# A change to a kernel

A Trainium2 kernel in raw Bass. Each change is traced through the code before it is run; then its result is given, and at the end why.

## The inputs

From the reference program:

~~~python
D_MODEL = 2048
BATCH = 1
SEQ = 256
DEPTH = 2
HG_WIDTH = D_MODEL // 4
MLA_WIDTH = D_MODEL // 2
RW_WIDTH = D_MODEL // 4
MIX_WIDTH = HG_WIDTH + MLA_WIDTH + RW_WIDTH
HG_HEAD_DIM = 128
HG_HEADS = HG_WIDTH // HG_HEAD_DIM
HG_CHUNK = 64
MLA_NOPE = 128
MLA_ROPE = 64
MLA_V = 128
MLA_HEADS = MLA_WIDTH // MLA_V
MLA_Q_RANK = 512
MLA_KV_RANK = 256
MLA_QK_DIM = MLA_NOPE + MLA_ROPE
ROPE_THETA = 10000.0
Q_BLOCK = 128
MASK_VALUE = -1e30
RW_HEAD = 64
RW_HEADS = RW_WIDTH // RW_HEAD
RW_W_RANK = 64
RW_A_RANK = 64
RW_V_RANK = 32
RW_G_RANK = 128
RW_GN_EPS = 64e-5
RW_SIZES = (RW_WIDTH, RW_WIDTH, RW_WIDTH, RW_W_RANK, RW_A_RANK, RW_G_RANK)
RW_IN = sum(RW_SIZES)
IN_SIZES = (HG_WIDTH, HG_WIDTH, HG_WIDTH, HG_WIDTH, MLA_Q_RANK, MLA_KV_RANK, MLA_ROPE, RW_IN)
IN_WIDTH = sum(IN_SIZES)
D_FF = ((8 * D_MODEL + 3 * 256 - 1) // (3 * 256)) * 256
RMS_EPS = 1e-6
kernel_name = "hymba_style_hgrn2_mla_rwkv7_hybrid"
~~~

The reference program's inputs, by name, type and shape:

~~~text
x: float32 [1, 256, 2048]
positions: int32 [1, 256]
attn_norm: float32 [2, 2048]
w_in: float32 [2, 2048, 4672]
hg_lower_bounds: float32 [2, 512]
hg_out_norm: float32 [2, 128]
mla_q_a_norm: float32 [2, 512]
mla_w_qb: float32 [2, 512, 1536]
mla_kv_a_norm: float32 [2, 256]
mla_w_kvb: float32 [2, 256, 2048]
mla_q_norm: float32 [2, 192]
mla_k_norm: float32 [2, 192]
rw_mu: float32 [2, 1792]
rw_w0: float32 [2, 512]
rw_w2: float32 [2, 64, 512]
rw_a0: float32 [2, 512]
rw_a2: float32 [2, 64, 512]
rw_g2: float32 [2, 128, 512]
rw_v0: float32 [1, 512]
rw_v1: float32 [1, 512, 32]
rw_v2: float32 [1, 32, 512]
rw_k_k: float32 [2, 512]
rw_k_a: float32 [2, 512]
rw_r_k: float32 [2, 8, 64]
rw_ln_w: float32 [2, 512]
rw_ln_b: float32 [2, 512]
w_o: float32 [2, 2048, 2048]
ffn_norm: float32 [2, 2048]
w_gate_up: float32 [2, 2048, 11264]
w_down: float32 [2, 5632, 2048]
~~~

## The kernel

This version passes the check below. Parts that the changes do not touch are left out, as marked.

~~~python
from contextlib import ExitStack
import numpy as np
import concourse.bass as bass
from concourse import mybir
F32 = mybir.dt.float32
F32R = mybir.dt.float32r
U32 = mybir.dt.uint32
I32 = mybir.dt.int32
ALU = mybir.AluOpType
ACT = mybir.ActivationFunctionType
AX = mybir.AxisListType
P = 128
D = 2048
SEQ = 256
TT = SEQ // P
DEPTH = 2
KT = D // P
CH = 512
# ... lines 19 to 21 left out
ROPE = 64
# ... lines 23 to 27 left out
RW_F = RW_IN // P
# ... lines 29 to 37 left out
IN_CHUNKS = [(c * CH, CH) for c in range(5)] + [(2560, 320)] + [(2880 + c * CH, CH) for c in range(3)] + [(4416, 256)]
# ... lines 39 to 41 left out
N_IN = len(IN_CHUNKS) * 4
# ... lines 43 to 47 left out
FFN_AT = N_IN + N_PLAIN + N_O
assert N_IN % 4 == N_PLAIN % 4 == N_O % 4 == N_FFN % 4 == 0
PARAM_COLS = dict(hg_lb=4, q_a=4, kv_a=2, gq=1, gk=1, mu=14, w0=4, a0=4, v0=4, k_k=4, k_a=4, r_k=4, ln_w=4, ln_b=4)
CONST_COLS = dict(ident=128, hg_masks=8 * 128, attn=384, reset=1024, ones2=128, idst=64, strict_lo=64,
                  strict_up=64, incl_up=64, pair_lo=64, pair_up=64, lev_lo=5 * 64, inv_freq=32)
LORA_COLS = dict(wa=512, g2=512, v1=128, v2=512)
WO_ORDER = [(0, 0), (0, 1), (0, 2), (1, 0), (0, 3)] + [(1, j) for j in (1, 2, 3)] + [(c, j) for c in (2, 3) for j in range(4)]
MIX_KEPT = [1, 2, 3, 0]
HG_LEVELS = [0, 64, 32, 16, 8, 4, 2, 1]
RW_LEVELS = [2, 4, 8, 16, 32]
# ... lines 58 to 67 stand in the diff
    at, out = 0, {}
    for name, n in cols.items():
        out[name] = (at, at + n)
        at += n
# ... lines 72 to 75 left out
def build(nc, stream, x_in, positions, params, consts, lora, gains, rows, out):
    with ExitStack() as ctx:
# ... lines 78 to 84 left out
        gain = sb("gain", [P, D])
# ... lines 86 to 90 left out
        derived = sb("derived", [P, DEPTH, 12 + RW_F])
# ... lines 92 to 106 left out
        arena = sb("arena", [P, ARENA])
# ... lines 108 to 117 left out
        RING_END = 16384
# ... lines 119 to 121 left out
        blocks = gain[:, 0:2 * CH]
        moved = gain[:, 2 * CH:4 * CH]
        bounce = nc.dram_tensor("bounce", (P, 2 * CH), F32).ap()
        p_rw = at(RING_END, RW_F, TT, P)
        p_mla = at(RING_END + 3584, TT, 832)
        p_hg = at(RING_END + 5248, TT, 2048)
        HG_AT = RING_END + 5248 + 4096
        ring_gain = gain[:, :].rearrange("p (n h t) -> p n h t", n=2, h=4)
# ... lines 130 to 133 left out
        hg_e = [ring_gain[:, 0], ring_gain[:, 1], at(HG_AT + 3072, 4, SEQ), at(RING_END + 5248 + 2048, 4, SEQ)]
        hg_kend, hg_qbeg, hg_logf = hg_e[0], hg_e[1], hg_e[2]
        hg_diag = at(RING_END + 5248, 8, P)
        hg_gate = p_hg[:, :, 1536:2048]
        hg_k128 = at(HG_AT + 4096, 4, P)
        hg_cross = hg_k128
# ... lines 140 to 145 stand in the diff
        qaT = at(MB + 5632, 4, SEQ)
        kvaT = at(RING_END + 4608, 2, SEQ)
        mla_sq = at(MB + 512, 3072)
# ... lines 149 to 153 left out
        probsT = at(RINGS, MLA_H, 384)
        rT = at(RINGS + 7168, 4, SEQ)
        rkT = at(RING_END + 13952, SEQ)
# ... lines 157 to 164 stand in the diff
        rw_b = at(1024, 4, SEQ)
        rw_a = at(3072, 4, SEQ)
        rw_kk = at(RING_END + 3584, 4, SEQ)
# ... lines 168 to 173 left out
        v_st = gain[:, 0:1024].rearrange("p (n i) -> p n i", i=RC)
# ... lines 175 to 193 left out
        psum = ctx.enter_context(nc.psum_tensor("psum", [P, 8, CH], F32))
        def bank(b, n=1):
            return psum[:, b:b + n, :].rearrange("p a b -> p (a b)")
        def C(name):
            return con[:, CON[name][0]:CON[name][1]]
        ident = C("ident")
# ... lines 200 to 203 left out
        def par_of(l, name):
            return par[:, l, PAR[name][0]:PAR[name][1]]
# ... lines 206 to 221 left out
        def S(name):
            if name not in names:
                names[name] = sem(name)
            return names[name]
# ... lines 226 to 230 left out
        def x_move_at(n, c):
            return other_moves((n - 1) // 2) + sum(PAIRS) * (n // 2) - (3 if n % 2 else 0) + c + 1
        def other_moves(layer):
            return (EARLY_MOVES + 3) * (layer + 1) + 3 * layer
        def early_move_at(layer, k):
            return layer * (EARLY_MOVES + 6 + sum(PAIRS)) + k + 1
# ... lines 237 to 243 left out
        def _(sp):
            def load_x(c):
                cols = slice(c * CH, (c + 1) * CH)
                sp.dma_start(x[:, :, cols], x_in.rearrange("(t p) d -> p t d", p=P)[:, :, cols]).then_inc(x_in_sem[c], 16)
            sp.dma_start(gain_row, gains.rearrange("n (k p) -> (n k) p", p=P)).then_inc(gain_in, 16)
            load_x(0)
            def move(n):
# ... lines 251 to 254 left out
                sp.wait_ge(S("bounced"), n)
                sp.dma_start(moved, bounce).then_inc(S("moved"), 16)
            def x_move(n, c):
                sp.wait_ge(S("blocks_turned"), x_move_at(n, c))
                sp.wait_ge(S("hT_ready"), 4 * n + c)
                move(64 * x_move_at(n, c))
            for l in range(DEPTH):
                g0, s0 = l * SLOTS_PER_LAYER, l * SPLIT_PER_LAYER
                for j in range(FFN_AT):
                    if j < N_IN + 4:
                        if l or j >= 4:
                            sp.wait_ge(lo_done, 2 * (s0 + j - 3))
                    elif j < N_IN + N_PLAIN + 4:
                        sp.wait_ge(S("mla_up_mm"), N_PLAIN * l + j - N_IN - 3)
                    else:
                        sp.wait_ge(lo_done, 2 * (s0 + j - N_PLAIN - 3))
                    n = 4 * (IN_CHUNKS[j // 4][1] if j < N_IN else 384 if j < N_IN + 4
                             else 256 if j < N_IN + N_PLAIN else CH)
                    at_o = j - N_IN - N_PLAIN
                    src = j if at_o < 0 else j - at_o + 4 * WO_ORDER[at_o][0] + WO_ORDER[at_o][1]
                    sp.dma_start(raw[:, j % 4, 0:n], stream[g0 + src, :, 0:n]).then_inc(raw_in[j % 4], 16)
                    if l == 0 and j < 3:
# ... lines 277 to 287 stand in the diff
                n_at, p0 = 0, sum(PAIRS) * l
                for pairs in PAIRS:
                    def load(i, j):
                        at_j = n_at + j
                        sp.wait_ge(lo_done, i * 16 + 2 * (s0 + N_IN + N_O + at_j - 3))
                        src = g0 + FFN_AT + at_j
                        sp.dma_start(raw[:, at_j % 4, :],
                                     stream[src, :, :] if isinstance(i, int) else
                                     stream[bass.ds(i * 8 + src, 1), :, :].rearrange("o p n -> (o p) n")).then_inc(
                                         raw_in[at_j % 4], 16)
                    def act_move(i):
                        sp.wait_ge(S("blocks_turned"), i + (p0 + other_moves(l) + 1))
# ... lines 300 to 304 left out
                    with sp.Fori(1, pairs) as i:
# ... lines 306 to 317 left out
            for c in range(3):
                cols = slice(c * CH, (c + 1) * CH)
                sp.wait_ge(S("x_added"), 12 * DEPTH - 3 + c)
                sp.dma_start(out.rearrange("(t p) d -> p t d", p=P)[:, :, cols], x[:, :, cols]).then_inc(out_done, 16)
            for t in range(TT):
                sp.wait_ge(S("last_added"), t + 1)
                sp.dma_start(out[t * P:(t + 1) * P, 3 * CH:D], x[:, t, 3 * CH:D]).then_inc(out_done, 16)
            sp.wait_ge(out_done, 80)
        @block.gpsimd
        def _(pool):
# ... lines 328 to 344 left out
            for l in range(DEPTH):
# ... lines 346 to 357 left out
                u(tt(rope_tab[:, 0, :, :], g1, cos, ALU.mult))
                u(tt(rope_tab[:, 1, :, :], g2, sin, ALU.mult))
                u(tt(rope_tab[:, 2, :, :], g2, cos, ALU.mult))
# ... lines 361 to 366 stand in the diff
                u(tt(k1, x1, cos, ALU.mult))
                u(tt(k_turned, x2, sin, ALU.mult))
                u(tt(k2, x2, cos, ALU.mult))
                settle()
                v(tt(k1, k1, k_turned, ALU.subtract))
# ... lines 372 to 377 stand in the diff
                x1, x2 = qr4[:, :, :, 0:32], qr4[:, :, :, 32:64]
                o1, o2 = ro4[:, :, 0:8, 0:32], ro4[:, :, 0:8, 32:64]
                u(tt(o1, x1, tab(0), ALU.mult))
# ... lines 381 to 386 left out
                pool.sem_inc(S("mla_rope_done"), 1)
        @block.scalar
        def _(act):
# ... lines 390 to 392 left out
            def half_hi(g4, s4, j, hf, w=CH):
# ... lines 394 to 396 left out
                nc.scalar.activation(w_hi[:, q % HALF_RING, 0:2 * w], raw[:, j % 4, hf * 2 * w:(hf + 1) * 2 * w],
                                     ACT.Copy).then_inc(hi_done, 1)
# ... lines 399 to 408 left out
            def x_hi(n, c):
                if by_dma(n, c):
                    act.wait_ge(S("moved"), 16 * x_move_at(n, c))
# ... lines 412 to 449 left out
            act.wait_ge(S("gain_turned"), 1)
            nc.scalar.activation(gain_col[:, :], bank(6)[:, 0:2 * DEPTH * KT], ACT.Copy).then_inc(S("gain_col_ready"), 1)
            for l in range(DEPTH):
# ... lines 453 to 463 stand in the diff
                        tables()
                    if l == j == 0:
                        x_hi(0, 0)
                    split_hi(g4, s4, j, IN_CHUNKS[j // 4][1])
# ... lines 468 to 471 left out
                    moved_rows = moved.rearrange("p (b n e) -> p n b e", n=8, e=32)
                    if j == HG_SILU_Q:
                        act.wait_ge(S("moved"), 16 * early_move_at(l, 0))
                        nc.scalar.activation(hg_q.rearrange(in_blocks, t=TT, e=32), moved_rows, ACT.Silu).then_inc(
                            S("hg_gates_ready"), 1)
                    if j == HG_GATES:
                        act.wait_ge(S("moved"), 16 * early_move_at(l, 1))
                        nc.scalar.activation(hg_sig.rearrange(in_blocks, t=TT, e=32), moved_rows, ACT.Sigmoid).then_inc(
                            S("hg_gates_ready"), 1)
                        nc.scalar.activation(hg_k.rearrange(in_blocks, t=TT, e=32), moved_rows, ACT.Sigmoid,
                                             scale=-1.0).then_inc(S("hg_gates_ready"), 1)
                    if j == HG_LOGF:
                        act.wait_ge(S("hg_sig_floor"), ev)
                        act.wait_ge(S("derived_ready"), 1)
                        for h in range(HG_H):
                            nc.scalar.activation(hg_logf[:, h, :], hg_sig[:, h, :], ACT.Ln, bias=derived[:, l, h:h + 1],
                                                 scale=derived[:, l, 4 + h:5 + h]).then_inc(S("hg_logf"), 1)
                    for k in range(1, 8):
# ... lines 490 to 497 left out
                        nc.scalar.activation(hg_e[k % 4], hg_b if k == 1 else hg_e[k % 4], ACT.Exp).then_inc(
                            S("hg_exp"), 1)
                    if j == HG_CROSS_OUT:
                        act.wait_ge(S("hg_cross_mm"), ev)
                        nc.scalar.activation(hg_cross.rearrange("p h t -> p (h t)"), bank(4), ACT.Copy).then_inc(
                            S("hg_cross_ready"), 1)
                    if j == HG_SILU:
                        act.wait_ge(S("p_ready"), len(IN_CHUNKS) * l + 4)
# ... lines 506 to 513 left out
                    if j == MLA_SQUARES:
                        act.wait_ge(S("p_ready"), len(IN_CHUNKS) * l + 6)
                        act.wait_ge(S("hg_level_mm"), 8 * l + 5)
                        for k, (a, b) in enumerate(((0, 512), (512, 768), (768, 832))):
                            for t in range(TT):
                                nc.scalar.activation(hg_e[0].rearrange("p h t -> p (h t)")[:, 0:b - a], p_mla[:, t, a:b],
                                                     ACT.Square, accum_out=small[:, 8 + 2 * k + t:9 + 2 * k + t]).then_inc(
                                                         S("mla_in_squares"), 1)
                                act.wait_ge(S("mla_in_squares"), 6 * l + 2 * k + t + 1)
                    if j == MLA_STD:
# ... lines 524 to 542 stand in the diff
                scaled(3, 8, 4, 6)
                sq4 = mla_sq.rearrange("p (t n) -> p t n", t=TT)
                def up_out(c):
                    act.wait_ge(S("mla_up_mm"), 8 * l + c + 1)
# ... lines 547 to 556 left out
                    dst = qrow[:, :, c * 384:(c + 1) * 384] if c < 4 else kvrow[:, :, (c - 4) * CH:(c - 3) * CH]
                    nc.scalar.activation(dst, psum[:, b0:b0 + 2, 0:w], ACT.Copy).then_inc(S("mla_up_ready"), 1)
                def q_std():
                    act.wait_ge(S("mla_q_sums"), ev)
                    nc.scalar.activation(small[:, 80:96], small[:, 32:48], ACT.Sqrt, bias=eps, scale=1.0 / NOPE)
                    nc.scalar.activation(small[:, 96:112], small[:, 48:64], ACT.Sqrt, bias=eps,
                                         scale=1.0 / ROPE).then_inc(S("mla_q_std"), 1)
                def k_std(hf):
                    act.wait_ge(S("mla_k_sums"), 2 * l + hf + 1)
                    nc.scalar.activation(small[:, 112 + 8 * hf:120 + 8 * hf], small[:, 64 + 8 * hf:72 + 8 * hf],
                                         ACT.Sqrt, bias=eps, scale=1.0 / NOPE).then_inc(S("mla_k_std"), 1)
                def q_out(hf):
# ... lines 569 to 571 left out
                    nc.scalar.activation(qnT[hf].rearrange("p h t -> p (h t)"), bank(6 - 2 * hf, 2),
                                         ACT.Copy, scale=par_of(l, "gq")).then_inc(S("mla_qT_ready"), 1)
                def k_out(hf):
                    act.wait_ge(S("mla_k_turned"), 2 * l + hf + 1)
                    nc.scalar.activation(knT[:, 4 * hf:4 * hf + 4, :].rearrange("p h t -> p (h t)"), bank(4 + 2 * hf, 2),
                                         ACT.Copy, scale=par_of(l, "gk")).then_inc(S("mla_kT_ready"), 1)
# ... lines 578 to 585 left out
                def probs_out(p):
                    act.wait_ge(S("mla_p_turned"), 4 * l + p + 1)
                    b0 = 4 + 2 * (p % 2)
                    nc.scalar.activation(probsT[:, 2 * p:2 * p + 2, :], psum[:, b0:b0 + 2, 0:384],
                                         ACT.Copy).then_inc(S("mla_pT_ready"), 1)
                def mix_out(hf):
                    act.wait_ge(S("rw_ab_done"), ev)
                    act.wait_ge(S("mla_o_mm"), 2 * l + hf + 1)
                    nc.scalar.activation(hT_hi[:, 4 + 4 * hf:8 + 4 * hf, :], bank(4 + 2 * hf, 2).rearrange(
                        "p (h t) -> p h t", h=4), ACT.Copy).then_inc(S("mla_mix_hi"), 1)
# ... lines 596 to 604 left out
                def gt_out(k):
                    last = k == len(RW_LEVELS) - 1
                    for hf in range(2):
                        h8 = slice(8 * hf, 8 * hf + 8)
                        act.wait_ge(S("rw_gt_mm"), 10 * l + 2 * k + hf + 1)
                        if last:
                            g3 = bank(hf).rearrange("p (n t) -> p n t", n=8)
                            nc.scalar.activation(g_t[UPPER[0], h8, 32:64], g3[UPPER[0], :, 32:64], ACT.Copy, scale=-1.0)
                            nc.scalar.activation(g_t[UPPER[1], h8, 32:64], g3[UPPER[1], :, 32:64], ACT.Copy,
                                                 scale=-1.0).then_inc(S("rw_gt_ready"), 1)
                        else:
                            nc.scalar.activation(g_t[:, h8, :].rearrange("p a b -> p (a b)"), bank(hf),
                                                 ACT.Copy, scale=-1.0).then_inc(S("rw_gt_ready"), 1)
                up_out(0)
                scaled(4, 12, 2, 0)
                act.wait_ge(S("rw_shifted"), 4 * l + 4)
                nc.scalar.activation(pm[:, 13, :], pm[:, 13, :], ACT.Sigmoid).then_inc(S("rw_lora_in"), 1)
                nc.scalar.activation(pm[0:64, 12, :], pm[0:64, 12, :], ACT.Tanh).then_inc(S("rw_lora_in"), 1)
                for j in range(4):
                    nc.scalar.activation(rw_tmp[:, j, :], rw_k[:, j, :], ACT.Square,
                                         scale=par_of(l, "k_k")[:, j:j + 1]).then_inc(S("rw_kk_squares"), 1)
                up_out(1)
                for j in range(4):
                    nc.scalar.activation(rkb[:, j, :], C("ones2"), ACT.Copy, scale=par_of(l, "r_k")[:, j:j + 1]).then_inc(
                        S("rkb_ready"), 1)
                act.wait_ge(S("rw_lora_mm"), 2 * l + 1)
                for j in range(4):
                    nc.scalar.activation(rw_w[:, j, :], bank(0, 2)[:, j * SEQ:(j + 1) * SEQ], ACT.Sigmoid,
                                         bias=par_of(l, "w0")[:, j:j + 1]).then_inc(S("rw_w_ready"), 1)
                act.wait_ge(S("rw_lora_mm"), 2 * l + 2)
                for j in range(4):
                    nc.scalar.activation(rw_a[:, j, :], bank(2, 2)[:, j * SEQ:(j + 1) * SEQ], ACT.Sigmoid,
                                         bias=par_of(l, "a0")[:, j:j + 1]).then_inc(S("rw_a_ready"), 1)
                up_out(2)
                act.wait_ge(S("rw_a_ready"), 4 * ev)
                for j in range(4):
                    nc.scalar.activation(rw_factor[:, j, :], rw_a[:, j, :], ACT.Identity, bias=derived[:, l, 8 + j:9 + j],
                                         scale=par_of(l, "k_a")[:, j:j + 1]).then_inc(S("rw_factor"), 1)
                if l == 0:
                    nc.scalar.activation(v_first[:, :, :], rw_v, ACT.Copy)
                else:
                    act.wait_ge(S("rw_v1_mm"), l)
                    nc.scalar.activation(rw_bonus[0:32, 0, :], bank(2)[0:32, 0:SEQ], ACT.Copy).then_inc(S("rw_v1_ready"), 1)
# ... lines 648 to 652 left out
                if l:
                    act.wait_ge(S("rw_v2_mm"), l)
                    for j in range(4):
                        nc.scalar.activation(rw_bonus[:, j, :], bank(2, 2)[:, j * SEQ:(j + 1) * SEQ], ACT.Sigmoid,
                                             bias=par_of(l, "v0")[:, j:j + 1]).then_inc(S("rw_vmix_ready"), 1)
# ... lines 658 to 697 left out
                for c in range(NC):
                    act.wait_ge(S("rw_sa_mm"), NC * l + c + 1)
                    nc.scalar.activation(sa.rearrange("p a b -> p (a b)"), bank(1)[:, 0:256], ACT.Copy).then_inc(
# ... lines 701 to 708 left out
                for n in range(2, N_O):
# ... lines 710 to 719 left out
                    if n == 4:
                        act.wait_ge(S("rw_out"), ev)
                        nc.scalar.activation(hT_hi[:, 12:16, :], y_out, ACT.Copy).then_inc(S("rw_mix_hi"), 1)
                    for i, k in enumerate(MIX_KEPT):
                        if n == min(4 + i, 6):
                            k4 = slice(4 * k, 4 * k + 4)
                            nc.scalar.activation(act_hi[:, k4, :], hT_hi[:, k4, :].bitcast(F32), ACT.Copy).then_inc(
# ... lines 727 to 735 left out
                for part, pairs in enumerate(PAIRS):
                    fresh = part == 0
                    makes_norm = part == len(PAIRS) - 1 and l < DEPTH - 1
                    def pair(i, first):
                        gi, si = i * 2 + g4f, i * 2 + s4f
                        for j in range(8):
                            if j == 6:
# ... lines 743 to 747 left out
                                nc.scalar.activation(silu[:, 1, :], psum[:, 1, :], ACT.Silu, scale=rstd[:, 1:2]).then_inc(
# ... lines 749 to 754 left out
                    def turned_hi(i, p0):
                        act.wait_ge(S("moved"), i * 16 + 16 * (p0 + other_moves(l) + 1))
                        k = bass.ds(i * 4, 4) if not isinstance(i, int) else slice(4 * i, 4 * i + 4)
                        nc.scalar.activation(act_hi[:, k, :].rearrange("p k (t b e) -> p (k t) b e", t=TT, e=32),
                                             moved.rearrange("p (b n e) -> p n b e", n=8, e=32),
                                             ACT.Copy).then_inc(S("act_hi_ready"), 1)
# ... lines 761 to 774 left out
        def _(dve):
# ... lines 776 to 786 left out
            def vs(ins, name, value):
                ins.then_inc(S(name), 1)
                dve.wait_ge(S(name), value)
            tt, ts, stt = nc.vector.tensor_tensor, nc.vector.tensor_scalar, nc.vector.scalar_tensor_tensor
            red, rec, cp = nc.vector.tensor_reduce, nc.vector.reciprocal, nc.vector.tensor_copy
            ADD, SUB, MUL, MAX = ALU.add, ALU.subtract, ALU.mult, ALU.max
# ... lines 793 to 797 left out
            def split_lo(s4, j, w=CH):
                half_lo(s4, j, 0, w)
                half_lo(s4, j, 1, w)
# ... lines 801 to 810 stand in the diff
                dve.wait_ge(S("hT_hi_ready"), 4 * n + c + 1)
                if by_dma(n, c):
                    m4 = moved.rearrange("p (b k t e) -> p k t b e", b=4, k=4, t=TT)
# ... lines 814 to 836 left out
            def add_x(s, j, c, n_added):
# ... lines 838 to 841 left out
                dve.sem_inc(acc_free[b0 // 2], 1)
            def tables():
# ... lines 844 to 863 left out
                dve.sem_inc(S("angle_ready"), 1)
# ... lines 865 to 881 left out
                dve.sem_inc(S("derived_ready"), 1)
            for l in range(DEPTH):
                ev = l + 1
                s4 = l * SPLIT_PER_LAYER // 4
                def store_p(c):
                    w = IN_CHUNKS[c][1]
                    dst = (p_hg[:, :, c * CH:(c + 1) * CH] if c < 4 else p_mla[:, :, 0:512] if c == 4
# ... lines 889 to 891 left out
                    for t in range(TT):
                        src = psum[:, 2 * (c % 2) + t, 0:w]
# ... lines 894 to 898 left out
                    dve.sem_inc(acc_free[c % 2], 1)
                    dve.sem_inc(S("p_ready"), 1)
# ... lines 901 to 912 left out
                def factors(k):
                    m = HG_LEVELS[k]
                    dve.wait_ge(S("hg_exp"), 8 * l + k + 1)
                    if k < 2:
                        dst, src = ((hg_kend, hg_k), (hg_qbeg, hg_q))[k]
                        v(tt(dst, dst, src, MUL))
                        if k == 1:
                            dve.sem_inc(S("hg_factors"), 1)
# ... lines 921 to 924 left out
                    vs(tt(e[:, :, 1, :], e[:, :, 1, :], qq[:, :, 1, :], MUL), "hg_factors", 7 * l + k)
                def masked(k):
# ... lines 927 to 937 left out
                    dve.sem_inc(S("hg_masked"), 1)
                def shift(n, f0, n_f, b0):
                    dve.wait_ge(S("rw_scaled"), 4 * l + n)
                    for f in range(f0, f0 + n_f):
                        u(stt(pm[:, f, 1:SEQ], bank(b0, 2)[:, (f - f0) * SEQ:(f - f0 + 1) * SEQ - 1], par_of(l, "mu")[:, f:f + 1],
# ... lines 943 to 959 stand in the diff
                        x_lo(0, 0)
                    split_lo(s4, j, IN_CHUNKS[j // 4][1])
                    if l == 0 and 0 < j < 3:
                        x_lo(0, j)
                    norm_tail(2 * l, j)
                    if j == HG_GATES:
                        v(nc.vector.memset(hg_diag[:, :, :], 0.0))
                        dve.wait_ge(S("hg_gates_ready"), 3 * l + 2)
                        vs(ts(hg_sig[:, :, :], hg_sig[:, :, :], TINY, None, MAX), "hg_sig_floor", ev)
                        dve.wait_ge(S("hg_gates_ready"), 3 * ev)
                        dve.wait_ge(S("derived_ready"), 1)
                        v(tt(hg_k, hg_k, along(derived[:, l, 4:8], SEQ), MUL))
                        dve.sem_inc(S("hg_qk_ready"), 1)
                    if j == HG_LOGF:
                        dve.wait_ge(S("hg_logf"), 4 * ev)
                        v(nc.vector.tensor_tensor_scan(hg_b.rearrange(flat), C("reset"), hg_logf.rearrange(flat), 0.0,
                                                       MUL, ADD))
# ... lines 977 to 979 left out
                        dve.sem_inc(S("hg_exponent"), 2)
# ... lines 981 to 989 left out
                    if j == HG_CROSS:
# ... lines 991 to 996 left out
                        dve.sem_inc(S("hg_cross_factors"), 1)
                    if j == HG_GAIN:
# ... lines 999 to 1004 left out
                        dve.sem_inc(S("hg_gate_ready"), 1)
# ... lines 1006 to 1009 left out
                    if j == HG_NORMED:
# ... lines 1011 to 1014 left out
                        vs(tt(hg_o, hg_o, hg_gate, MUL), "hg_o_ready", ev)
                    if j == MLA_SQUARES:
                        dve.wait_ge(S("mla_in_squares"), 6 * ev)
                        for k, n in enumerate((Q_RANK, KV_RANK, ROPE)):
                            u(ts(small[:, 16 + 2 * k:18 + 2 * k], small[:, 8 + 2 * k:10 + 2 * k], 1.0 / n, EPS, MUL, ADD))
                        settle()
                        dve.sem_inc(S("mla_in_var"), 1)
                    if j == MLA_NORMED:
                        dve.wait_ge(S("mla_in_std"), ev)
                        v(rec(small[:, 8:14], small[:, 24:30]))
                        for t in range(TT):
                            u(ts(p_mla[:, t, 0:512], p_mla[:, t, 0:512], small[:, 8 + t:9 + t], None, MUL))
                            u(ts(p_mla[:, t, 512:768], p_mla[:, t, 512:768], small[:, 10 + t:11 + t], None, MUL))
# ... lines 1028 to 1041 stand in the diff
                def q_sums(h0, h1):
                    nope = small[:, 32:48].rearrange("p (t h) -> p t h", t=TT)
                    rope = small[:, 48:64].rearrange("p (t h) -> p t h", t=TT)
                    dve.wait_ge(S("mla_q_squares"), 4 * l + h1 // 2)
                    u(red(nope[:, :, h0:h1], sq4[:, :, h0:h1, 0:NOPE], AX.X, ADD))
                    u(red(rope[:, :, h0:h1], sq4[:, :, h0:h1, NOPE:QK], AX.X, ADD))
                    if h1 == MLA_H:
                        settle()
                        dve.sem_inc(S("mla_q_sums"), 1)
                def q_norm():
# ... lines 1052 to 1061 left out
                    dve.sem_inc(S("mla_q_scaled"), 1)
# ... lines 1063 to 1066 left out
                def k_norm(hf):
# ... lines 1068 to 1073 left out
                    dve.sem_inc(S("mla_k_normed"), 1)
# ... lines 1075 to 1080 left out
                def score_max(p):
# ... lines 1082 to 1089 left out
                    dve.sem_inc(S("mla_max"), 1)
                def probs(p):
# ... lines 1092 to 1101 left out
                    dve.sem_inc(S("mla_probs"), 1)
# ... lines 1103 to 1107 left out
                shift(4, 12, 2, 0)
                dve.wait_ge(S("rw_w_ready"), 4 * ev)
                v(nc.vector.tensor_tensor_scan(rw_b.rearrange(flat), C("reset"), rw_w.rearrange(flat), 0.0, MUL, ADD))
# ... lines 1111 to 1114 left out
                dve.sem_inc(S("rw_exponent"), 1)
# ... lines 1116 to 1121 left out
                dve.sem_inc(S("rw_kk_scale"), 1)
                if l:
                    dve.wait_ge(S("rw_v1_mm"), l)
# ... lines 1125 to 1130 stand in the diff
                settle()
                dve.sem_inc(S("rw_kk_normed"), 1)
                dve.wait_ge(S("rw_factor"), 4 * ev)
                v(tt(rw_k, rw_k, rw_factor, MUL))
                v(tt(rw_tmp, rw_r, rw_k, MUL))
                dve.sem_inc(S("rw_rk"), 1)
                if l:
# ... lines 1138 to 1140 left out
                    dve.sem_inc(S("rw_v_ready"), 1)
# ... lines 1142 to 1164 left out
                def level(k):
                    last = k == len(RW_LEVELS) - 1
                    for hf in range(2):
# ... lines 1168 to 1174 left out
                        else:
# ... lines 1176 to 1179 left out
                            dve.sem_inc(S("rw_xt"), 1)
# ... lines 1181 to 1184 left out
                dve.sem_inc(S("rw_x"), 1)
                dve.sem_inc(S("rw_xt"), 1)
# ... lines 1187 to 1226 left out
                dve.sem_inc(S("rw_y_centred"), 1)
# ... lines 1228 to 1234 left out
                dve.sem_inc(S("rw_y_normed"), 1)
# ... lines 1236 to 1321 left out
                if l == DEPTH - 1:
                    for t in range(TT):
                        xs = x[:, t, 3 * CH:D]
                        dve.wait_ge(S("last_tile_mm"), t + 1)
                        tt(xs, xs, psum[:, 2 + t, :], ADD).then_inc(S("last_added"), 1)
        @block.tensor
        def _(pe):
            mm, tr = nc.tensor.matmul, nc.tensor.transpose
            pe.sem_inc(half_used, HALF_RING)
            pe.sem_inc(acc_free[0], 1)
            pe.sem_inc(acc_free[1], 1)
# ... lines 1333 to 1395 left out
            tr(bank(6)[:, 0:2 * DEPTH * KT], gain_row, ident[0:2 * DEPTH * KT, 0:2 * DEPTH * KT]).then_inc(
                S("gain_turned"), 1)
            for l in range(DEPTH):
# ... lines 1399 to 1406 left out
                def level(k):
                    if k >= 2:
                        pe.wait_ge(S("hg_masked"), 8 * l + k - 1)
# ... lines 1410 to 1429 left out
                def rw_turn(f0, n_f, b0):
                    for f in range(n_f):
                        for t in range(TT):
                            last = tr(bank(b0, 2)[:, f * SEQ + t * P:f * SEQ + (t + 1) * P], p_rw[:, f0 + f, t, :], ident)
                    last.then_inc(S("rw_turned"), 1)
                for j in range(N_IN):
                    c = j // 4
                    if j % 4 == 0:
                        pe.wait_ge(acc_free[c % 2], acc0 + c // 2 + 1)
                    if c == 0:
# ... lines 1440 to 1457 stand in the diff
                            for t in range(TT):
# ... lines 1459 to 1467 stand in the diff
                            for t in range(TT):
                                last = tr(bank(4)[:, k * SEQ + t * P:k * SEQ + (t + 1) * P],
                                          p_mla[:, t, (4 + k) * P:(5 + k) * P], ident)
# ... lines 1471 to 1477 stand in the diff
                            level(k)
                    if j == HG_CROSS:
                        pe.wait_ge(S("hg_cross_factors"), ev)
                        pe.wait_ge(S("hg_masked"), 8 * l + 1)
# ... lines 1482 to 1485 left out
                    if j == HG_OUT:
                        pe.wait_ge(S("hg_masked"), 8 * ev)
                        pe.wait_ge(S("p_ready"), len(IN_CHUNKS) * l + 3)
                        for d in range(TT):
                            for h in range(HG_H):
                                o = psum[:, 4 + d, h * P:(h + 1) * P]
                                vv = [p_hg[:, t, 1024 + h * P:1024 + (h + 1) * P] for t in range(TT)]
# ... lines 1493 to 1496 left out
                pe.wait_ge(S("mla_inT_ready"), 6 * ev)
                g4 = (l * SLOTS_PER_LAYER + N_IN) // 4
                def up(c):
                    if c == 1:
                        pe.wait_ge(S("rw_shifted"), 4 * l + 3)
# ... lines 1502 to 1506 left out
                    w, nk, src = (384, 4, qaT) if c < 4 else (CH, 2, kvaT)
# ... lines 1508 to 1512 left out
                def q_turn(hf):
                    pe.wait_ge(S("mla_up_ready"), 8 * l + 2 * hf + 2)
                    for h in range(4):
                        for t in range(TT):
                            last = tr(bank(6 - 2 * hf, 2)[:, h * SEQ + t * P:h * SEQ + (t + 1) * P],
                                      qrow[:, t, (4 * hf + h) * QK:(4 * hf + h) * QK + NOPE], ident)
                    last.then_inc(S("mla_q_turned"), 1)
                def k_turn(hf):
# ... lines 1521 to 1525 left out
                    for h in range(4):
                        for t in range(TT):
                            last = tr(bank(4 + 2 * hf, 2)[:, h * SEQ + t * P:h * SEQ + (t + 1) * P],
# ... lines 1529 to 1535 stand in the diff
                        pe.wait_ge(S("mla_kT_ready"), 2 * l + 1)
                    for k in ks:
                        for t in range(TT):
                            o = bank(6, 2)[:, k * SEQ + t * P:k * SEQ + (t + 1) * P] if k < 4 else bank(4)[:, t * P:(t + 1) * P]
                            last = tr(o, ro[:, t, k * P:(k + 1) * P], ident)
# ... lines 1541 to 1638 left out
                pe.wait_ge(S("p_ready"), len(IN_CHUNKS) * ev)
# ... lines 1640 to 1905 left out
~~~

## The check

Each version is built for the chip and then run in the instruction-level simulator with its race detector on. The run must end, and the outputs must be finite and agree with the reference within bounds. A version can fail by a data race, a semaphore race, a deadlock, NaN or inf, wrong values, a read of memory that it has not written, or a refusal by the build. The simulator fills memory that was never written with NaN and refuses most reads of bytes that still belong to an earlier tile.

## Change 1, to the kernel above

~~~diff
--- before.py
+++ after.py
@@ -58,10 +58,10 @@
 HG_LEVEL_SLOT = [14, 17, 20, 21, 23, 24, 26, 27]
 HG_SILU_Q, HG_GATES, HG_LOGF, HG_CROSS, HG_CROSS_OUT, HG_SILU, HG_GAIN, HG_OUT = 10, 14, 15, 18, 21, 24, 28, 30
 HG_SQUARES, HG_STD, HG_NORMED = 33, 34, 35
-MLA_SQUARES, MLA_STD, MLA_NORMED, MLA_TURN_Q, MLA_Q_OUT, MLA_TURN_KV = 28, 29, 31, 32, 34, 38
-RW_TURN_R, HG_TURN_O, RW_TURN_V = 34, 36, 39
-EARLY_MOVES = 2
-HG_BLOCKS, HG_MOVE = [6, 10], [9, 13]
+MLA_SQUARES, MLA_STD, MLA_NORMED, MLA_Q_OUT, MLA_TURN_KV = 28, 29, 31, 34, 38
+RW_R_OUT, RW_K_OUT, HG_TURN_O, RW_TURN_V = 36, 39, 36, 39
+EARLY_MOVES = 5
+BLOCKS_AT, MOVE_AT = [6, 10, 31, 33, 36], [9, 13, 34, 36, 39]
 X_HI_AT = [8, 11, 15]
 X_MOVE_AT = [9, 13]
 def offsets(cols):
@@ -140,6 +140,7 @@
         hg_q128 = rkb
         hg_o = hg_q.rearrange("p h t -> p (h t)").rearrange("p (t n) -> p t n", t=TT)
         hg_sq = hg_k
+        shifted = hg_e[3]
         qrow = at(RINGS, TT, MLA_H * QK)
         kvrow = at(RINGS + 3072, TT, MLA_H * 2 * NOPE)
         MB = RING_END + 5248
@@ -157,8 +158,8 @@
         q_rope = at(MB + 512, TT, 512)
         q_turned = at(MB + 1536, TT, 256).rearrange("p t (h n) -> p t h n", n=32)
         k_rope = at(RING_END + 14208, TT, ROPE)
-        k_turned = gain[:, 1024:1024 + 64].rearrange("p (t n) -> p t n", t=TT)
-        k_gained = gain[:, 1088:1088 + 128].rearrange("p (t n) -> p t n", t=TT)
+        k_turned = p_mla[:, :, 0:32]
+        k_gained = p_mla[:, :, 768:832]
         eps = small[:, 240:241]
         pm = at(RING_END, RW_F, SEQ)
         rw_r, rw_k, rw_v = pm[:, 0:4, :], pm[:, 4:8, :], pm[:, 8:12, :]
@@ -277,11 +278,15 @@
                         load_x(j + 1)
                     if l and j == 0:
                         x_move(2 * l, 2)
-                    if j in HG_MOVE:
-                        k = HG_MOVE.index(j)
+                    if j in MOVE_AT:
+                        k = MOVE_AT.index(j)
                         sp.wait_ge(S("blocks_turned"), early_move_at(l, k))
-                        if k:
+                        if k == 1:
                             sp.wait_ge(S("hg_gates_ready"), 3 * l + 1)
+                        if k == 3:
+                            sp.wait_ge(S("mla_inT_ready"), 6 * l + 4)
+                        if k == 4:
+                            sp.wait_ge(S("rw_scaled"), 4 * l + 1)
                         move(64 * early_move_at(l, k))
                     if at_o in X_MOVE_AT:
                         x_move(2 * l + 1, X_MOVE_AT.index(at_o))
@@ -361,6 +366,7 @@
                 u(tt(rope_tab[:, 3, :, :], g1, sin, ALU.mult))
                 pool.wait_ge(S("mla_in_normed"), l + 1)
                 pool.wait_ge(S("hg_o_mm"), l + 1)
+                pool.wait_ge(S("blocks_turned"), early_move_at(l, 2))
                 v(tt(k_gained, k_rope, over(row[:, 192:256], TT, ROPE), ALU.mult))
                 x1, x2 = k_gained[:, :, 0:32], k_gained[:, :, 32:64]
                 k1, k2 = ro4[:, :, 8, 0:32], ro4[:, :, 8, 32:64]
@@ -372,6 +378,7 @@
                 v(tt(k_turned, x1, sin, ALU.mult))
                 v(tt(k2, k2, k_turned, ALU.add))
                 v(nc.gpsimd.tensor_copy(ro4[:, :, 9, :], ro4[:, :, 8, :]))
+                pool.sem_inc(S("mla_rope_done"), 1)
                 pool.wait_ge(S("mla_q_scaled"), l + 1)
                 def tab(k):
                     return rope_tab[:, k, :, :].unsqueeze(2).broadcast_to([P, TT, 8, 32])
@@ -453,11 +460,22 @@
                 ev = l + 1
                 g4, s4 = l * SLOTS_PER_LAYER // 4, l * SPLIT_PER_LAYER // 4
                 def scaled(n, f0, n_f, b0):
-                    act.wait_ge(S("rw_turned"), 4 * l + n)
+                    act.wait_ge(S("rw_turned"), 2 * l + n - 2)
                     act.wait_ge(S("derived_ready"), 1)
                     for f in range(f0, f0 + n_f):
                         last = nc.scalar.activation(pm[:, f, :], bank(b0, 2)[:, (f - f0) * SEQ:(f - f0 + 1) * SEQ], ACT.Copy,
                                                     scale=derived[:, l, 12 + f:13 + f])
+                    last.then_inc(S("rw_scaled"), 1)
+                moved_k = moved.rearrange("p (b k t e) -> p k t b e", b=4, k=4, t=TT)
+                def scaled_rows(n, f0):
+                    act.wait_ge(S("moved"), 16 * early_move_at(l, 2 + n))
+                    if n > 1:
+                        act.wait_ge(S("rw_shifted"), 4 * l + n - 1)
+                    for dst, scale in ((pm[:, f0:f0 + 4, :], derived[:, l, 12 + f0:16 + f0]),
+                                       (shifted, par_of(l, "mu")[:, f0:f0 + 4])):
+                        for f in range(4):
+                            last = nc.scalar.activation(dst[:, f, :].rearrange("p (t b e) -> p t b e", t=TT, b=4),
+                                                        moved_k[:, f], ACT.Copy, scale=scale[:, f:f + 1])
                     last.then_inc(S("rw_scaled"), 1)
                 for j in range(N_IN):
                     if l == 0 and j == 8:
@@ -524,19 +542,20 @@
                         act.wait_ge(S("mla_in_var"), ev)
                         nc.scalar.activation(small[:, 24:30], small[:, 16:22], ACT.Sqrt).then_inc(S("mla_in_std"), 1)
                     if j == MLA_Q_OUT:
-                        act.wait_ge(S("mla_in_turned"), 2 * l + 1)
+                        act.wait_ge(S("moved"), 16 * early_move_at(l, 2))
                         for k in range(4):
-                            nc.scalar.activation(qaT[:, k, :], bank(6, 2)[:, k * SEQ:(k + 1) * SEQ], ACT.Copy,
-                                                 scale=par_of(l, "q_a")[:, k:k + 1]).then_inc(S("mla_inT_ready"), 1)
-                    if j == RW_TURN_R + 2:
-                        scaled(1, 0, 4, 6)
+                            nc.scalar.activation(qaT[:, k, :].rearrange("p (t b e) -> p t b e", t=TT, b=4), moved_k[:, k],
+                                                 ACT.Copy, scale=par_of(l, "q_a")[:, k:k + 1]).then_inc(
+                                                     S("mla_inT_ready"), 1)
+                    if j == RW_R_OUT:
+                        scaled_rows(1, 0)
                     if j == HG_TURN_O + 1:
                         act.wait_ge(S("hg_o_turned"), ev)
                         nc.scalar.activation(hT_hi[:, 0:4, :], bank(4, 2).rearrange("p (h t) -> p h t", h=4),
                                              ACT.Copy).then_inc(S("hg_mix_hi"), 1)
-                    if j == HG_TURN_O + 2:
-                        scaled(2, 4, 4, 6)
-                act.wait_ge(S("mla_in_turned"), 2 * ev)
+                    if j == RW_K_OUT:
+                        scaled_rows(2, 4)
+                act.wait_ge(S("mla_in_turned"), ev)
                 for k in range(2):
                     nc.scalar.activation(kvaT[:, k, :], bank(4)[:, k * SEQ:(k + 1) * SEQ], ACT.Copy,
                                          scale=par_of(l, "kv_a")[:, k:k + 1]).then_inc(S("mla_inT_ready"), 1)
@@ -801,10 +820,11 @@
             def row_blocks(src, n_move):
                 for t in range(TT):
                     out4 = blocks.rearrange("p (q k t e) -> p t k q e", q=4, k=4, t=TT)[:, t]
-                    last = nc.vector.transpose(out4, src[:, t, :].rearrange("p (k q e) -> p k q e", k=4, q=4))
+                    last = nc.vector.transpose(out4, src[t].rearrange("p k (q e) -> p k q e", q=4))
                 vs(last, "blocks_turned", n_move)
             def x_turn_blocks(n, c):
-                row_blocks(x[:, :, c * CH:(c + 1) * CH], x_move_at(n, c))
+                row_blocks([x[:, t, c * CH:(c + 1) * CH].rearrange("p (k n) -> p k n", k=4) for t in range(TT)],
+                           x_move_at(n, c))
             def x_lo(n, c):
                 if n == c == 0:
                     dve.wait_ge(S("gain_col_ready"), 1)
@@ -943,17 +963,22 @@
                               pm[:, f, 1:SEQ], MUL, ADD))
                     settle()
                     dve.sem_inc(S("rw_shifted"), 1)
+                def shift_rows(n, f0):
+                    dve.wait_ge(S("rw_scaled"), 4 * l + n)
+                    z = pm[:, f0:f0 + 4, 1:SEQ]
+                    vs(tt(z, z, shifted[:, :, 0:SEQ - 1], ADD), "rw_shifted", 4 * l + n)
                 flat = "p h t -> p (h t)"
                 for j in range(N_IN):
                     if j == 2 and l:
                         add_x(s4, 0, 3, 12 * l)
                     if j > 2 and j % 4 == 2:
                         store_p(j // 4 - 1)
-                    if j in HG_BLOCKS:
-                        k = HG_BLOCKS.index(j)
+                    if j in BLOCKS_AT[:2] + BLOCKS_AT[3:]:
+                        k = BLOCKS_AT.index(j)
                         if k:
                             dve.wait_ge(S("bounced"), 64 * early_move_at(l, k - 1))
-                        row_blocks(p_hg[:, :, k * CH:(k + 1) * CH], early_move_at(l, k))
+                        row_blocks([p_hg[:, t, k * CH:(k + 1) * CH].rearrange("p (k n) -> p k n", k=4) if k < 2 else
+                                    p_rw[:, 4 * (k - 3):4 * (k - 2), t, :] for t in range(TT)], early_move_at(l, k))
                     if l == 0 and j == 8:
                         tables()
                     if l == j == 0:
@@ -1028,14 +1053,16 @@
                             u(ts(k_rope[:, t, :], p_mla[:, t, 768:832], small[:, 12 + t:13 + t], None, MUL))
                         settle()
                         dve.sem_inc(S("mla_in_normed"), 1)
-                    if j == RW_TURN_R + 2:
-                        shift(1, 0, 4, 6)
+                        row_blocks([p_mla[:, t, 0:CH].rearrange("p (k n) -> p k n", k=4) for t in range(TT)],
+                                   early_move_at(l, 2))
+                    if j == RW_R_OUT:
+                        shift_rows(1, 0)
                     if j == HG_TURN_O + 1:
                         dve.wait_ge(S("hg_mix_hi"), ev)
                         vs(tt(hT_lo[:, 0:4, :], bank(4, 2).rearrange("p (h t) -> p h t", h=4), hT_hi[:, 0:4, :].bitcast(F32),
                               SUB), "hg_o_used", ev)
-                    if j == HG_TURN_O + 3:
-                        shift(2, 4, 4, 6)
+                    if j == RW_K_OUT:
+                        shift_rows(2, 4)
                 store_p(len(IN_CHUNKS) - 1)
                 shift(3, 8, 4, 6)
                 sq4 = mla_sq.rearrange("p (t h d) -> p t h d", t=TT, d=QK)
@@ -1125,6 +1152,7 @@
                     v(tt(rw_v, rw_v, v_first[:, :, :], SUB))
                 q_sums(6, 8)
                 dve.wait_ge(S("rw_kk_mm"), 2 * ev)
+                dve.wait_ge(S("mla_rope_done"), 2 * l + 1)
                 for j in range(4):
                     u(stt(rw_kk[:, j, :], bank(0, 2)[:, j * SEQ:(j + 1) * SEQ], par_of(l, "k_k")[:, j:j + 1], rw_k[:, j, :],
                           MUL, MUL))
@@ -1440,18 +1468,6 @@
                         first_slot(2 * l, s4, j, 0)
                     else:
                         slots(s4, [j], 4 * (j % 4), KT, 2 * (c % 2), hT_hi, hT_lo, IN_CHUNKS[c][1])
-                    if j == MLA_TURN_Q:
-                        pe.wait_ge(S("mla_in_normed"), ev)
-                        pe.wait_ge(S("hg_masked"), 8 * ev)
-                        for k in range(4):
-                            for t in range(TT):
-                                last = tr(bank(6, 2)[:, k * SEQ + t * P:k * SEQ + (t + 1) * P],
-                                          p_mla[:, t, k * P:(k + 1) * P], ident)
-                        last.then_inc(S("mla_in_turned"), 1)
-                    if j == RW_TURN_R:
-                        pe.wait_ge(S("p_ready"), len(IN_CHUNKS) * l + 7)
-                        pe.wait_ge(S("mla_inT_ready"), 6 * l + 4)
-                        rw_turn(0, 4, 6)
                     if j == HG_TURN_O:
                         pe.wait_ge(S("hg_o_ready"), ev)
                         for h in range(HG_H):
@@ -1459,9 +1475,6 @@
                                 last = tr(bank(4, 2)[:, h * SEQ + t * P:h * SEQ + (t + 1) * P], hg_o[:, t, h * P:(h + 1) * P],
                                           ident)
                         last.then_inc(S("hg_o_turned"), 1)
-                        pe.wait_ge(S("p_ready"), len(IN_CHUNKS) * l + 8)
-                        pe.wait_ge(S("rw_shifted"), 4 * l + 1)
-                        rw_turn(4, 4, 6)
                     if j == MLA_TURN_KV:
                         pe.wait_ge(S("hg_o_used"), ev)
                         for k in range(2):
@@ -1471,7 +1484,7 @@
                         last.then_inc(S("mla_in_turned"), 1)
                     if j == RW_TURN_V:
                         pe.wait_ge(S("p_ready"), len(IN_CHUNKS) * l + 9)
-                        pe.wait_ge(S("rw_shifted"), 4 * l + 2)
+                        pe.wait_ge(S("hg_masked"), 8 * ev)
                         rw_turn(8, 4, 6)
                     for k in range(8):
                         if j == HG_LEVEL_SLOT[k]:
@@ -1529,7 +1542,7 @@
                                       kvrow[:, t, (4 * hf + h) * 256:(4 * hf + h) * 256 + NOPE], ident)
                     last.then_inc(S("mla_k_turned"), 1)
                 def r_turn(ks):
-                    pe.wait_ge(S("mla_rope_done"), ev)
+                    pe.wait_ge(S("mla_rope_done"), 2 * ev)
                     if ks[0] == 0:
                         pe.wait_ge(S("mla_up_ready"), 8 * ev)
                     else:
~~~

### Trace

1. The hunks, in order.
   - Constants: `EARLY_MOVES` 2→5. `BLOCKS_AT` is 6,10,31,33,36 and `MOVE_AT` is 9,13,34,36,39. `MLA_TURN_Q` and `RW_TURN_R` are gone.
   - `shifted = hg_e[3]`. `k_turned` and `k_gained` move from `gain` into `p_mla`.
   - SP: five moves, with new waits for k=3 and k=4.
   - Pool: a wait on `blocks_turned` and a second increment of `mla_rope_done`.
   - ACT: `rw_turned` target 2l+n-2, new `scaled_rows`, `qaT` read from `moved`, `mla_in_turned` waited at ev.
   - DVE: `row_blocks` takes a list, new `shift_rows`, move 2 made at j=31, a `mla_rope_done` wait before `rw_kk`.
   - PE: three turns removed; `RW_TURN_V` waits `hg_masked`; `r_turn` waits 2*ev.

2. Move numbering, with S = sum(PAIRS). Layer 0 early moves are 1..5. `other_moves(0)`=8, so `x_move_at(1,c)`=8-3+c+1=6..8. FFN moves start at 9, and `x_move_at(2,c)`=9+S..11+S. Layer 1 early moves: (5+6+S)+k+1=12+S..16+S. `other_moves(1)`=19, so `x_move_at(3,c)`=17+S..19+S, and pair moves start at 20+S. No gap and no repeat.

3. Is the layout of a moved tile right? `row_blocks` writes `(q k t e)`, 4·4·2·32=1024 columns. For k=3 the source is `p_rw[:, 0:4, t, :]`, for k=4 `p_rw[:, 4:8, t, :]`, for k=2 `p_mla[:, t, 0:512]` as 4×128. Each gives [P,4,4,32]. The reader is `"p (b k t e) -> p k t b e"`, the view of `m4` in the existing `x_lo`, and the destination `(t b e)` is 2·4·32=256 tokens. The shapes and token order agree.

4. Are the sources stored first? There are 10 chunks, so N_IN=40. `store_p(j//4-1)` stores chunk 5 at j=26, 6 at 30, 7 at 34 and 8 at 38, all on DVE. Move 3 (chunk 6) is made at 33 and move 4 (chunk 7) at 36. Move 2 follows the normalisation and its `settle()`. Source bytes precede readers in each case.

5. `blocks` is `gain[:, 0:1024]`, the bytes of `hg_e[0]`. At j=31 DVE writes it. ACT's scratch squares there were finished at `mla_in_squares` 6*ev, waited at j=28; ACT itself waited `hg_level_mm` 8l+5, past the level-4 reads. Moves 3 and 4 wait `bounced` for moves 2 and 3. After move 4, `shift_rows(2,4)` waits `rw_scaled` 4l+2, whose producer waits `moved` of move 4, so the later x blocks find it drained.

6. `moved` is `gain[:, 1024:2048]`, the bytes of `hg_e[1]`. Its last level is 5. PE's level 7 waits `hg_masked` 8l+6 and HG_OUT at j=30 waits 8*ev. Where DVE issues `masked(5)` is left out; PE's level 7 at slot 27 could hardly run without it before DVE reaches 31. Overwrites: move 2 follows DVE's `hg_gates_ready` 3*ev; move 3 waits `mla_inT_ready` 6l+4; move 4 waits `rw_scaled` 4l+1. These also prove that the preceding `bounce` read landed, since each reader waited for `moved`.

7. Can the chain deadlock? DVE at j=33 waits `bounced` of move 2, issued by SP at 34. SP at 34 needs `lo_done` for slots 0..30, already split. DVE at 36 waits move 3, issued by SP at 36 once ACT's j=34 output is done; that needs raw 34 (already issued) and move 2. SP at 36 needs slots 0..32, done. SP at 39 needs slots 0..35, done before DVE's j=36 block, then `blocks_turned` 5 and `rw_scaled` 1. ACT's j=36 output needs move 3 only. ACT at 37 needs PE's j=36 turn, which needs DVE's `split_lo` 36 and `hg_o_ready` from 35; DVE splits 36 before `shift_rows(1,0)`. At 39, SP issues raw 39 before the move. The chain runs out without a cycle.

8. `shifted` is at RING_END+7296..8320, inside `p_hg[:, 1, 0:1024]`. V starts at column 1024 and the gate at 1536, so neither is hit. Level 7's operand lived there; ACT writes at 36 after move 3, which DVE started at 33, after HG_OUT's required masks (placement left out, but PE's j=30 needs all eight). The second fill waits `rw_shifted` 4l+1. Next, `mla_sq` is RING_END+5760..8832 and overlaps `shifted`. Does the first square, in `up_out(0)`, race with `shift_rows(2,4)`? It follows `mla_up_mm`, whose slot 40 needs a DVE split after the loop; `shift_rows` ended with its own `vs` wait at 39. Ordered, on the printed structure.

9. Could Pool's `ro` or `rope_tab` share `shifted`? Their values must live through the `mla_sq` writes, which cover all of `shifted`; so they cannot lie there.

10. Arithmetic: `pm` gets raw×derived, `shifted` raw×mu, and DVE adds `shifted[0:255]` to `pm[1:256]`. This equals the old `stt` from PSUM. `pm` and `p_rw` share bytes tile for tile, and the transposes of those tiles completed before `moved`. `derived_ready` is missing in `scaled_rows`, but ACT waited for it at HG_LOGF.

11. Pool scratch: `k_gained` uses columns 768:832, whose reader (the `k_rope` scaling) settled before `mla_in_normed`. `k_turned` uses 0:32, read by the move-2 transposes; the new `blocks_turned` wait covers it. PE's KV turn reads 512:768, disjoint. `kvaT` at RING_END+4608..5120 is t=1 columns 192..704, disjoint from 0:32 and 768:832. `rw_kk` at 3584..4608 does overlap; `dve.wait_ge(S("mla_rope_done"), 2 * l + 1)` stands before its write. Buffers possibly placed at 5184..5248 are left out.

12. Counts. `mla_rope_done` rises by 2 per layer; `r_turn` waits 2*ev. `rw_turned` is 2l+1 for V and 2l+2 for the LoRA tiles, matching n=3,4. `mla_in_turned` is one per layer. `rw_scaled` and `rw_shifted` still take four. Hidden users of these names cannot be checked.

13. Waits removed with the PE blocks. `mla_in_normed` before the KV turn: `hg_o_used` at DVE j=37 follows the j=31 settle. `hg_masked` 8*ev for banks 6 and 7: restored at `RW_TURN_V`. `p_ready` 7 and 8: the reader is now DVE itself. `rw_shifted` 1 and 2 guarded PSUM reads that no longer exist. For `qaT`, ACT lost the indirect `hg_masked` 8*ev; move 2 comes from DVE j=31, past the masks unless the hidden placement is odd.

14. Operand rules: the transposes stay SBUF to SBUF in 32×32 blocks of four bytes as before; Pool touches only SBUF; ACT's scales are [P,1] slices. All are forms the kernel already uses.

15. No fault emerged. The riskiest access is Pool's scratch inside `p_mla`, closed by the `blocks_turned` wait and by the `mla_rope_done` wait before `rw_kk`; next is `shifted` under `mla_sq`. What remains is unseen aliasing and the unseen mask placement, where a data race would be the likeliest failure. The forecast is a pass.

Verdict before the run: it passes the check (chance of passing: 79 in 100).

### Result

The version failed with a data race.

~~~text
RaceCondition: Single-core race (core 0)
WRITE(arena) without proper synchronization with prior op READ(arena) which is DVE instruction #227, but this WRITE is only synchronized with DVE instructions through #226.
Prior Instruction I-4376 : DVE TensorTensor wait:S[rw_scaled]>=2 out=[dt.float32@arena_set+17409:[[30720, 128], [256, 4], [1, 255]]] in=[dt.float32@arena_set+17409:[[30720, 128], [256, 4], [1, 255]], dt.float32@arena_set+23680:[[30720, 128], [256, 4], [1, 255]]] op=AluOpType.add  update:S[rw_shifted]++1
Current Instruction I-1630 : ACT Activation wait:S[mla_up_mm]>=1 out=[dt.float32@arena_set+22144:[[30720, 128], [1536, 2], [1, 384]]] in=[dt.float32@psum_set+2048:[[4096, 128], [512, 2], [1, 384]], 0, 1, 0] func=ActivationFunctionType.Square  update:S[mla_q_squares]++1
~~~

## Trying a fix

The message names ACT's first Square of `up_out(0)`, I-1630, writing `mla_sq` at 22144 with its second row at 23680. DVE's I-4376, #227, is `shift_rows(2, 4)`, reading `shifted` from 23680 = 16384 + 7296. ACT is ordered only through #226. Step 8 gave slot 40 a DVE split, but SP's `N_PLAIN` arithmetic leaves plain slots out of `lo_done`. `mla_up_mm` therefore likely reaches DVE only through its split of slot 39, just before the add. The change set this off by placing `shifted` there and removing PE's `rw_shifted` wait for `4 * l + 2` at `RW_TURN_V`. ACT must wait for that count before `mla_sq` is first written. Waiting on ACT, the overwriting engine, leaves PE's turn free of a dependence it no longer needs.

~~~diff
--- before.py
+++ after.py
@@ -635,4 +635,5 @@
                             nc.scalar.activation(g_t[:, h8, :].rearrange("p a b -> p (a b)"), bank(hf),
                                                  ACT.Copy, scale=-1.0).then_inc(S("rw_gt_ready"), 1)
+                act.wait_ge(S("rw_shifted"), 4 * l + 2)
                 up_out(0)
                 scaled(4, 12, 2, 0)
~~~

The add itself raises `rw_shifted` to `4 * l + 2`, so ACT's squares in both layers now follow its read. Its producer, `scaled_rows(2, 4)`, stands earlier on ACT, so no cycle appears. No count changes, and the later increment for `4 * l + 3` follows the counted ones on DVE. The remaining risk is a second race through left-out aliases, or another order that PE's removed wait carried to an unseen line. A pass is more likely than not. Chance of passing: 77 in 100.

The patched version passed the check.

The run confirms that the add was the unordered reader and, with no race left, that no second fault was hidden from this check; the patched version was not run on a chip. The patch cures the fault and gives up only the overlap of the second shift with `up_out(0)` and what follows it on ACT. PE's removed wait could return instead. The path through slot 39 remains a guess at left-out lines.

## Why change 1 failed

The rule that decides is in the message: two engines' conflicting accesses need a semaphore chain. Before the change the second shift read PSUM, and PE's old wait stood ahead of `up(0)`. The Trainium skill's architecture overview says engines run in parallel and unsynced access to the same memory is a real hazard, so a late add on a chip could take squares into `pm` (not run).

The trace in hindsight. The trace's forecast of a pass was wrong. Step 8 found the overlap, then closed it with "whose slot 40 needs a DVE split after the loop", which the race shows to be false: had `mla_up_mm` followed a DVE split made after the loop, ACT would have been ordered past the add. In layer 0, loading slot 40 waits for `lo_done` 2*(40-3) = 74, that is slots 0 to 36, which DVE splits before its j=39 add. The `vs` wait that step 8 also cites holds DVE, not ACT.

Step 13 was incomplete: "`rw_shifted` 1 and 2 guarded PSUM reads that no longer exist" ignored that the second wait also ordered everything PE did later, `up(0)` included. Between the loop and the first Square, ACT's printed waits are on `mla_in_turned`, `rw_turned`, `derived_ready` and `mla_up_mm`, and no printed wait makes any of their increments follow the add. The printed `rw_shifted` wait in `up` is under `c == 1`, too late for that Square. The patched version gives ACT that order directly.

To carry over. When a change places an operand in reused bytes, or drops a wait that ordered later work after a read of such bytes, trace from the next writer of those bytes back to an increment made by that reader, or by a later compute instruction or drain of its engine, and confirm each link in the printed waits.
